# A change to a kernel

A Trainium2 kernel in Tile. Each change is traced through the code before it is run; then its result is given, and at the end why.

## The reference

~~~python
import math
import jax, jax.numpy as jnp
from jax import lax
import numpy as np
D_MODEL = 1024
BATCH = 1
SEQ = 512
DEPTH = 2
HEAD_DIM = 64
A_GROUPS = ((128, 1), (512, 4), (2048, 16))
A_HEADS_PER_GROUP = 4
A_HEADS = A_HEADS_PER_GROUP * len(A_GROUPS)
A_WIDTH = A_HEADS * HEAD_DIM
B_HEADS = D_MODEL // HEAD_DIM
B_WIDTH = B_HEADS * HEAD_DIM
N_A = DEPTH // 2
N_B = DEPTH - N_A
D_FF = 2816
CONV_W = 3
ROPE_DIM = HEAD_DIM // 4
ROPE_THETA = 500000.0
BLK = 128
EPS = 1e-6
NEG = -1e30
kernel_name = "yoco_dilated_fox_convffn_trunk"
def rms_norm(x, g):
    x32 = x.astype(jnp.float32)
    y = x32 * lax.rsqrt(jnp.mean(x32 * x32, axis=-1, keepdims=True) + EPS)
    return (y * g.astype(jnp.float32)).astype(x.dtype)
def rope_tables(T):
    pos = jnp.arange(T, dtype=jnp.float32)
    inv = ROPE_THETA ** (-jnp.arange(0, ROPE_DIM, 2, dtype=jnp.float32) / ROPE_DIM)
    ang = pos[:, None] * inv[None, :]
    return jnp.cos(ang), jnp.sin(ang)
def apply_rope(t, cos, sin):
    half = ROPE_DIM // 2
    c = cos[None, :, None, :].astype(t.dtype)
    s = sin[None, :, None, :].astype(t.dtype)
    x1 = t[..., :half]
    x2 = t[..., half:ROPE_DIM]
    return jnp.concatenate([x1 * c - x2 * s, x2 * c + x1 * s, t[..., ROPE_DIM:]], axis=-1)
def banded_attention(q, k, v, n_back):
    N, L, H, D = q.shape
    nb = L // BLK
    qb = q.reshape(N, nb, BLK, H, D)
    kb = k.reshape(N, nb, BLK, H, D)
    vb = v.reshape(N, nb, BLK, H, D)
    def with_prev(t):
        prev = jnp.pad(t[:, :-1], ((0, 0), (1, 0), (0, 0), (0, 0), (0, 0)))
        return jnp.concatenate([prev, t], axis=2)
    kc, vc = with_prev(kb), with_prev(vb)
    s = jnp.einsum('nbqhd,nbkhd->nbhqk', qb, kc).astype(jnp.float32) * (D ** -0.5)
    rel = (jnp.arange(BLK)[:, None] + BLK) - jnp.arange(2 * BLK)[None, :]
    band = (rel >= 0) & (rel <= n_back)
    has_prev = (jnp.arange(nb)[:, None, None] > 0) | (jnp.arange(2 * BLK)[None, None, :] >= BLK)
    mask = band[None] & has_prev
    s = jnp.where(mask[None, :, None], s, NEG)
    m = jnp.max(s, axis=-1, keepdims=True)
    p = jnp.exp(s - m)
    l = jnp.sum(p, axis=-1, keepdims=True)
    o = jnp.einsum('nbhqk,nbkhd->nbqhd', (p / l).astype(v.dtype), vc)
    lse = (m + jnp.log(l))[..., 0]
    return o.reshape(N, L, H, D), lse.transpose(0, 1, 3, 2).reshape(N, L, H)
def dilated_mixer(xn, w_qkv, w_o, cos, sin):
    B, T, _ = xn.shape
    qkv = xn @ w_qkv
    q, k, v = jnp.split(qkv, 3, axis=-1)
    q = apply_rope(q.reshape(B, T, A_HEADS, HEAD_DIM), cos, sin)
    k = apply_rope(k.reshape(B, T, A_HEADS, HEAD_DIM), cos, sin)
    v = v.reshape(B, T, A_HEADS, HEAD_DIM)
    G = A_HEADS_PER_GROUP
    outs, lses = [], []
    for g, (window, r) in enumerate(A_GROUPS):
        L = T // r
        Lp = -(-L // BLK) * BLK
        def gather(t):
            t = t[:, :, g * G:(g + 1) * G].reshape(B, L, r, G, HEAD_DIM)
            t = t.transpose(0, 2, 1, 3, 4).reshape(B * r, L, G, HEAD_DIM)
            return jnp.pad(t, ((0, 0), (0, Lp - L), (0, 0), (0, 0)))
        o, lse = banded_attention(gather(q), gather(k), gather(v), window // r)
        o = o[:, :L].reshape(B, r, L, G, HEAD_DIM).transpose(0, 2, 1, 3, 4).reshape(B, T, G, HEAD_DIM)
        lse = lse[:, :L].reshape(B, r, L, G).transpose(0, 2, 1, 3).reshape(B, T, G)
        outs.append(o)
        lses.append(lse)
    alpha = jax.nn.softmax(jnp.stack(lses, axis=0), axis=0)
    o = jnp.concatenate([outs[g] * alpha[g][..., None].astype(outs[g].dtype)
                         for g in range(len(A_GROUPS))], axis=2)
    return o.reshape(B, T, A_WIDTH) @ w_o
def fox_mixer(xn, w_q, w_o, k, v, c):
    B, T, _ = xn.shape
    q = (xn @ w_q).reshape(B, T, B_HEADS, HEAD_DIM)
    c_t = c.transpose(0, 2, 1)
    scale = HEAD_DIM ** -0.5
    outs = []
    for i in range(T // BLK):
        q0, q1 = i * BLK, (i + 1) * BLK
        s = jnp.einsum('bqhd,bkhd->bhqk', q[:, q0:q1], k[:, :q1]).astype(jnp.float32) * scale
        s = s + (c_t[:, :, q0:q1, None] - c_t[:, :, None, :q1])
        causal = jnp.arange(q0, q1)[:, None] >= jnp.arange(q1)[None, :]
        s = jnp.where(causal, s, NEG)
        p = jax.nn.softmax(s, axis=-1).astype(v.dtype)
        outs.append(jnp.einsum('bhqk,bkhd->bqhd', p, v[:, :q1]))
    o = jnp.concatenate(outs, axis=1)
    return o.reshape(B, T, B_WIDTH) @ w_o
def conv_ffn(xn, w_up, cw, cb, w_down):
    a = xn @ w_up
    T = a.shape[1]
    ap = jnp.pad(a, ((0, 0), (CONV_W - 1, 0), (0, 0)))
    a = sum(ap[:, j:j + T] * cw[j] for j in range(CONV_W)) + cb
    gate, val = jnp.split(a, 2, axis=-1)
    return (jax.nn.gelu(gate, approximate=True) * val) @ w_down
def setup_inputs(seed: int = 0) -> dict:
    key = jax.random.key(seed)
    ks = jax.random.split(key, 14)
    def nrm(k, shape, fan_in):
        return jax.random.normal(k, shape, jnp.float32) * fan_in ** -0.5
    return {
        "x": jax.random.normal(ks[0], (BATCH, SEQ, D_MODEL), jnp.float32),
        "norm_gains": 1.0 + 0.05 * jax.random.normal(ks[1], (DEPTH, 4, D_MODEL), jnp.float32),
        "w_qkv_a": nrm(ks[2], (N_A, D_MODEL, 3 * A_WIDTH), D_MODEL),
        "w_o_a": nrm(ks[3], (N_A, A_WIDTH, D_MODEL), A_WIDTH),
        "w_q_b": nrm(ks[4], (N_B, D_MODEL, B_WIDTH), D_MODEL),
        "w_o_b": nrm(ks[5], (N_B, B_WIDTH, D_MODEL), B_WIDTH),
        "kv_norm": 1.0 + 0.05 * jax.random.normal(ks[6], (D_MODEL,), jnp.float32),
        "w_kvf": nrm(ks[7], (D_MODEL, 2 * B_WIDTH + B_HEADS), D_MODEL),
        "b_f": 3.0 + 0.5 * jax.random.normal(ks[8], (B_HEADS,), jnp.float32),
        "w_up": nrm(ks[9], (DEPTH, D_MODEL, 2 * D_FF), D_MODEL),
        "conv_w": nrm(ks[10], (DEPTH, CONV_W, 2 * D_FF), CONV_W),
        "conv_b": 0.01 * jax.random.normal(ks[11], (DEPTH, 2 * D_FF), jnp.float32),
        "w_down": nrm(ks[12], (DEPTH, D_FF, D_MODEL), D_FF),
    }
def reference(x, norm_gains, w_qkv_a, w_o_a, w_q_b, w_o_b, kv_norm, w_kvf, b_f,
              w_up, conv_w, conv_b, w_down):
    B, T, _ = x.shape
    cos, sin = rope_tables(T)
    h = x
    k_sh = v_sh = c_sh = None
    for l in range(DEPTH):
        g = norm_gains[l]
        if l < N_A:
            mix = dilated_mixer(rms_norm(h, g[0]), w_qkv_a[l], w_o_a[l], cos, sin)
        else:
            if l == N_A:
                kvf = rms_norm(h, kv_norm) @ w_kvf
                k_sh = kvf[..., :B_WIDTH].reshape(B, T, B_HEADS, HEAD_DIM)
                v_sh = kvf[..., B_WIDTH:2 * B_WIDTH].reshape(B, T, B_HEADS, HEAD_DIM)
                log_f = jax.nn.log_sigmoid((kvf[..., 2 * B_WIDTH:] + b_f).astype(jnp.float32))
                c_sh = jnp.cumsum(log_f, axis=1)
            j = l - N_A
            mix = fox_mixer(rms_norm(h, g[0]), w_q_b[j], w_o_b[j], k_sh, v_sh, c_sh)
        h = h + rms_norm(mix, g[1])
        f = conv_ffn(rms_norm(h, g[2]), w_up[l], conv_w[l], conv_b[l], w_down[l])
        h = h + rms_norm(f, g[3])
    return h
_drawn_inputs = setup_inputs
def setup_inputs(seed=0):
    import zlib
    import numpy as np
    out = dict(_drawn_inputs(seed))
    spreads = {}
    factors = {'conv_b': 4.734}
    for name, (base, spread) in spreads.items():
        noise = np.random.default_rng([zlib.crc32(name.encode()), seed]).standard_normal(out[name].shape)
        drawn = base * np.exp(spread * noise) if base else spread * noise
        out[name] = __import__('jax').numpy.asarray(drawn.astype(out[name].dtype))
    for name, factor in factors.items():
        out[name] = (out[name] * factor).astype(out[name].dtype)
    return out
~~~

## The kernel

This version passes the check below. Parts that the changes do not touch are left out, as marked.

~~~python
from contextlib import ExitStack
from itertools import chain
import concourse.bass as bass
import concourse.tile as tile
from concourse import mybir
from concourse.masks import make_identity
from concourse._compat import with_exitstack
F32 = mybir.dt.float32
F32R = mybir.dt.float32r
BF16 = mybir.dt.bfloat16
AF = mybir.ActivationFunctionType
ALU = mybir.AluOpType
# ... lines 13 to 17 left out
DFF = 2816
NF = DFF // 128
# ... lines 20 to 22 left out
SEVEN = 4, 5, 7, 8, 10, 11, 13, 14, 16, 17, 19
ADDED = (6, 9, 12, 15, 18), (18,)
ND = NF // 2
LAST = 3
class Weights:
    def __init__(self, nc, new_raw, new_pair, pieces):
        self.nc, self.new_raw, self.new_pair, self.pieces = nc, new_raw, new_pair, pieces
        self.ahead, self.ahead_dma = 4, 2
# ... lines 31 to 67 left out
    def high_added(self):
        self.high(True)
        self.low_added()
    def split(self, n):
        while self.n_split < min(n, len(self.pieces)):
            self.high()
            self.low()
    def get(self):
        self.n_get += 1
        self.split(self.n_get + self.ahead - 1)
        return self.ready.pop(self.n_get - 1)
@with_exitstack
def trunk_kernel(ctx, tc, x, norm_gains, w_qkv_a, w_o_a, w_q_b, w_o_b, kv_norm, w_kvf, b_f,
                 w_up, conv_w, conv_b, w_down, rope, out):
    nc = tc.nc
    act, dve, pool, pe, sp = nc.scalar, nc.vector, nc.gpsimd, nc.tensor, nc.sync
# ... lines 84 to 124 left out
    dT = [tc.dram_tile([ND, 128, 2048], F32, name=f"dT{l}") for l in range(2)]
    def add_ffn(l):
        for c in range(NF):
            add_cols(w_up[l], c * 128)
            add_cols(w_up[l], DFF + c * 128)
        for j in range(ND):
# ... lines 131 to 133 left out
        add_rows(w_down[l], range(1, NF, 2))
# ... lines 135 to 156 left out
    W = Weights(nc, new_raw, lambda: t8([128, 2, 1024], F32R, name="w"), pieces)
    ctx.enter_context(tc.manual_schedule())
    h = cst.tile([128, NB, D], F32, name="h")
    def load_x(b):
        sp.dma_start(h[:, b, :], xv[b * 128:(b + 1) * 128, :])
    def load_gain(src, name):
        t = t4([128, D], name=name)
        sp.dma_start(t, bass.AP(tensor=src.tensor, offset=src.offset, ap=[[0, 128], [1, D]]))
# ... lines 165 to 168 left out
    sp.dma_start(g_row, norm_gains[0:1, 0, :])
# ... lines 170 to 183 left out
    sp.dma_start(rp, rope)
# ... lines 185 to 200 left out
    pool.affine_select(mask0[:, 0:128], mask0[:, 0:128], pattern=[[1, 128]], compare_op=ALU.is_ge,
                       fill=NEG, base=0, channel_multiplier=-1)
    pool.affine_select(mask0[:, 128:256], mask0[:, 128:256], pattern=[[-1, 128]], compare_op=ALU.is_ge,
                       fill=NEG, base=0, channel_multiplier=1)
# ... lines 205 to 239 left out
    class Mix:
# ... lines 241 to 244 left out
        def part(self, b, n, o, s, last):
# ... lines 246 to 252 left out
            elif n == 0:
# ... lines 254 to 259 left out
            r = small(1, "rs")
            dve.reciprocal(r, sd)
            for s in parts:
                dve.scalar_tensor_tensor(h[:, b, s], m[:, s], r, h[:, b, s], ALU.mult, ALU.add)
                if done is not None:
                    done(s)
    def new_xT(name):
        hi = [t8([128, 4, T], F32R, name=f"{name}h{i}") for i in range(2)]
        lo = [t8([128, 4, T], F32R, name=f"{name}l{i}") for i in range(2)]
        return hi, lo
    def transpose_in(b, xn, xT, between=None):
        pts = []
        for i in range(2):
            pt = bank([128, 4, 128], name="xt_ps")
            for k in range(4):
                pe.transpose(pt[:, k, :], xn[:, (4 * i + k) * 128:(4 * i + k + 1) * 128], ident)
            pts.append(pt)
        s = slice(b * 128, b * 128 + 128)
        for i, pt in enumerate(pts):
            if i and between is not None:
                between()
            hi, lo = xT[0][i], xT[1][i]
            act.copy(hi[:, :, s], pt)
            dve.tensor_tensor(lo[:, :, s], pt, hi[:, :, s].bitcast(F32), ALU.subtract)
    def xs(xT, kc, s):
        return xT[0][kc // 4][:, kc % 4, s], xT[1][kc // 4][:, kc % 4, s]
    def feat_mm(w, xT, o, s):
        wh, wl = (t.rearrange("p (k c) -> p k c", k=8) for t in w)
        for kc in range(KD):
            bh, bl = xs(xT, kc, s)
            mm3(o[:, s], wh[:, kc, :], wl[:, kc, :], bh, bl, kc == 0, kc == KD - 1)
    ALL, LO, HI = slice(0, 512), slice(0, 256), slice(256, 512)
    class Proj:
        def __init__(self, KC, R, get_act):
            self.KC, self.R, self.get_act = KC, R, get_act
            self.w, self.banks, self.done = {}, {}, set()
        def weight(self, kc):
            while len(self.w) <= kc:
                self.w[len(self.w)] = W.get()
            return self.w[kc]
        def step(self, kc, b, hf):
            ah, al = self.get_act(kc)
            w = self.weight(kc)
            s = slice(b * 128, b * 128 + 128)
            if kc == 0:
                self.banks[b, hf] = bank([128, 512], name="acc")
            mm3(self.banks[b, hf], ah[:, s], al[:, s], w[0][:, H2[hf]], w[1][:, H2[hf]], kc == 0, kc == self.KC - 1)
        def both(self, kc, b):
            if (kc, b) not in self.done:
# ... lines 309 to 321 stand in the diff
                    if b == 2:
                        hook()
                    for kc in range(n):
                        self.both(kc, b)
            for b in range(NB):
                for hf in range(2):
                    for i in range(self.R):
                        if b == 0 and hf == 0:
                            W.ahead = ahead + self.R - i
                        self.step(n + i, b, hf)
                    bd.half(b, hf, hf, self.banks[b, hf])
            W.ahead = 4
    class Boundary:
        order = (0, 1, 2, 3)
        narrow = False
        def __init__(self, gain_mix, gain_next, name):
            self.mix, self.gain_next, self.name = Mix(gain_mix), gain_next, name
            self.xn, self.r = {}, {}
            self.xT = None
        def half(self, i, n, hf, o):
            b = self.order[i]
            self.mix.half(b, n, hf, o)
            if n == 0:
                if i >= 2:
                    self.transpose(self.order[i - 2])
                if i >= 1:
                    self.norm(self.order[i - 1])
            else:
                self.mix.add(b)
        def norm(self, b):
            self.r[b] = rstd_h(b)
            self.xn[b] = normed(b, self.r[b], by_half(self.gain_next))
        def transpose(self, b):
            if self.xT is None:
                self.xT = new_xT(self.name)
            transpose_in(b, self.xn.pop(b), self.xT)
    class SharedBoundary(Boundary):
        order = (2, 3, 0, 1)
        def __init__(self, gain_mix, gains, name):
            super().__init__(gain_mix, None, name)
            self.gains = gains
        def half(self, i, n, hf, o):
            b = self.order[i]
            self.mix.half(b, n, hf, o)
            if (i, n) == (3, 0):
                self.transpose(self.order[1], lambda: self.norm(self.order[2]))
            elif n == 0 and i >= 1:
                self.norm(self.order[i - 1])
            if n == 1:
# ... lines 371 to 404 left out
    class Final:
# ... lines 406 to 409 left out
        def out(self, b):
            self.mix.add(b, H2, lambda s: sp.dma_start(outv[b * 128:(b + 1) * 128, s], h[:, b, s]))
# ... lines 412 to 419 left out
    def first_products(bd, n):
        bd.norm(3)
        outs = [bank([128, T], name="first") for _ in range(n)]
        ws = []
        for i, o in enumerate(outs):
            ws.append(W.get())
            feat_mm(ws[i], bd.xT, o, LO)
            if i == 0:
                bd.transpose(2)
            if i == 2:
                bd.transpose(3)
        for w, o in zip(ws, outs):
            feat_mm(w, bd.xT, o, HI)
        return outs
    def load_conv(l):
        rows = t2([44, 4, 128], name="cv_rows")
        for j in range(3):
            sp.dma_start(rows[:, j, :], conv_w[l, j].rearrange("(c p) -> c p", p=128))
        sp.dma_start(rows[:, 3, :], conv_b[l].rearrange("(c p) -> c p", p=128))
# ... lines 439 to 446 left out
    def down_sums(pairs, place, queue, lag, behind):
        live, n = [], len(pairs)
        for i in range(n + lag + behind):
            if i < n:
                l, j = pairs[i]
                a, b = place()
                live.append((a, b))
                r = w_down[l][j * 256:j * 256 + 256, :].rearrange("(c p) d -> c p d", p=128)
                sp.dma_start(a, r[0])
                sp.dma_start(b[:, 0:512], r[1, :, 512:1024])
                sp.dma_start(b[:, 512:1024], r[1, :, 0:512])
            if 0 <= i - lag < n:
                a, b = live[i - lag]
                dve.tensor_tensor(a[:, 0:512], a[:, 512:1024], a[:, 0:512], ALU.subtract)
                dve.tensor_tensor(a[:, 512:1024], b[:, 0:512], a[:, 512:1024], ALU.subtract)
                dve.tensor_tensor(b[:, 0:512], b[:, 0:512], a[:, 0:512], ALU.subtract)
                dve.tensor_tensor(b[:, 512:1024], b[:, 512:1024], b[:, 0:512], ALU.subtract)
            i -= lag + behind
            if i >= 0:
                l, j = pairs[i]
                for q, t in enumerate(live[i]):
                    queue.dma_start(dT[l][j, :, q * 1024:q * 1024 + 1024], t)
            yield
    def in_one():
# ... lines 471 to 474 left out
    def ffn(l, bd, cp, nxt, ahead):
        hD = tc.dram_tile([NF, 128, T], F32, name="hD")
        sD = tc.dram_tile([ND, 128, 256], F32, name="sD")
        hc = {}
        def taps(c, banks, between=None):
            bb = t4([128, 2, T], name="bb")
            for s, ch in ((0, c), (1, NF + c)):
# ... lines 482 to 511 left out
            dve.tensor_tensor(v[0][:, :, LO], v[0][:, :, HI], v[0][:, :, LO], ALU.subtract)
            dve.tensor_tensor(v[0][:, :, HI], v[1][:, :, HI], v[0][:, :, HI], ALU.subtract)
            yield
            dve.tensor_tensor(v[1][:, :, HI], v[1][:, :, HI], v[0][:, :, LO], ALU.subtract)
            dve.tensor_tensor(v[1][:, :, LO], v[1][:, :, LO], v[1][:, :, HI], ALU.subtract)
            yield
            for X, src in ((XA, v[0]), (XB, v[1])):
                X += [t8([128, 4, T], F32R, name="xsh"), t8([128, 4, T], F32R, name="xsl")]
                for k in (0, 2):
                    act.copy(X[0][:, k:k + 2], src[:, k:k + 2])
                    dve.tensor_tensor(X[1][:, k:k + 2], src[:, k:k + 2], X[0][:, k:k + 2].bitcast(F32), ALU.subtract)
                    yield
        halves, rest, late = {}, {}, []
        def split_pair(pair, src, n=1024):
            act.copy(pair[:, 0, :n], src)
            yield
            dve.tensor_tensor(pair[:, 1, :n], src, pair[:, 0, :n].bitcast(F32), ALU.subtract)
        def add_low(w, raw):
            act.activation(w[:, 1], raw, AF.Copy, scale=-1.0)
            pool.dma_start(w[:, 1], raw, accum_op=ALU.add)
        def sub_low(w, raw, n=1024):
            dve.tensor_tensor(w[:, 1, :n], raw, w[:, 0, :n].bitcast(F32), ALU.subtract)
        def weights_a(c):
            if c >= NF:
                return
            if c not in SEVEN:
                for i in range(2):
                    if c in ADDED[i]:
                        W.high_added()
                    else:
                        W.high()
                        W.low()
                    yield
                return
            r0, r1 = W.take(2)
            w = [t8([128, 2, 1024], F32R, name="w") for _ in range(2)]
            sa, sb = (t4([128, 1024], name="wsum") for _ in range(2))
            a11, a12, a21, a22 = r0[:, 0:512], r0[:, 512:1024], r1[:, 0:512], r1[:, 512:1024]
            act.copy(w[0][:, 0], r0)
            if c - 1 not in SEVEN:
                add_low(w[0], r0)
            dve.tensor_tensor(sa[:, 0:512], a11, a21, ALU.subtract)
            dve.tensor_tensor(sb[:, 0:512], a21, a22, ALU.add)
            yield
            dve.tensor_tensor(sa[:, 512:1024], sb[:, 0:512], a11, ALU.subtract)
            if c - 1 not in SEVEN:
                act.copy(w[1][:, 0], sa)
                add_low(w[1], sa)
            v = [t.rearrange("p s (q k c) -> p s q k c", q=2, k=4) for t in w]
# ... lines 561 to 567 stand in the diff
                act.copy(w1[:, 0], sa)
                sub_low(w0, r0)
            w = [t8([128, 2, 1024], F32R, name="w") for _ in range(2)]
            dve.tensor_tensor(sb[:, 512:1024], a12, sa[:, 512:1024], ALU.subtract)
            act.copy(w[1][:, 0, 0:512], a22)
            if c - 1 in SEVEN:
                sub_low(w1, sa)
            yield
# ... lines 576 to 583 stand in the diff
            v = [t.rearrange("p s (q k c) -> p s q k c", q=2, k=4) for t in w]
            halves[c].update(S1=v[0][:, :, 0], S4=v[0][:, :, 1], A22=v[1][:, :, 0])
            yield
        acts, one, two, raws, later2 = {}, {}, {}, {}, {}
        H = slice(0, 512), slice(512, 1024)
        a11, s1_, s3_, s2_ = (slice(i * 256, i * 256 + 256) for i in range(4))
        def pair_load(j):
            if j < ND:
                acts[j] = k = t8([128, 1024], name="dact")
                sp.dma_start(k[:, 0:512], hD[2 * j])
                sp.dma_start(k[:, s2_], hD[2 * j + 1, :, 256:512])
        def pair_sums(j):
            pair_load(j + 1)
            k = acts[j]
            dve.tensor_tensor(k[:, s3_], k[:, a11], k[:, s1_], ALU.subtract)
            dve.tensor_tensor(k[:, s1_], k[:, s1_], k[:, s2_], ALU.add)
            dve.tensor_tensor(k[:, s2_], k[:, s1_], k[:, a11], ALU.subtract)
            pool.dma_start(sD[j], k[:, s2_])
        def pair_highs(j):
            raws[j] = [*W.take(2), acts.pop(j)]
            one[j] = [t8([128, 2, 1024], F32R, name="w") for _ in range(3)]
            for w, r in zip(one[j], raws[j]):
                act.copy(w[:, 0], r)
        def pair_lows(j):
            for w, r in zip(one[j], raws.pop(j)):
                dve.tensor_tensor(w[:, 1], r, w[:, 0].bitcast(F32), ALU.subtract)
        def load_two(j):
            if j < ND:
                later2[j] = k, r4 = t4([128, 768], name="dact2"), t2([128, 512], name="dt4")
                sp.dma_start(k[:, 0:256], sD[j])
                sp.dma_start(k[:, 256:768], hD[2 * j + 1])
                sp.dma_start(r4, dT[l][j, :, 1536:2048])
        def pair_two(j):
            if j >= ND:
                return
            r1, = W.take(1)
            load_two(j + 1)
            k, r4 = later2.pop(j)
            w, ac = t8([128, 2, 1024], F32R, name="w"), t8([128, 2048], F32R, name="w")
            t4l = t2([128, 512], F32R, name="dt4l")
            act.copy(w[:, 0], r1)
            dve.tensor_tensor(k[:, 0:256], k[:, 256:512], k[:, 0:256], ALU.subtract)
            act.copy(ac[:, 1536:2048], r4)
            act.copy(ac[:, 0:768], k)
            dve.tensor_tensor(w[:, 1], r1, w[:, 0].bitcast(F32), ALU.subtract)
            dve.tensor_tensor(t4l, r4, ac[:, 1536:2048].bitcast(F32), ALU.subtract)
            dve.tensor_tensor(ac[:, 768:1536], k, ac[:, 0:768].bitcast(F32), ALU.subtract)
            av = ac[:, 0:1536].rearrange("p (s c) -> p s c", s=2)
            two[j] = (av[:, 0], av[:, 1]), (w[:, 0], w[:, 1]), (ac[:, 1536:2048], t4l)
# ... lines 633 to 661 left out
        def run(steps):
            for _ in steps:
                pass
        def down(nxt, ahead):
# ... lines 666 to 669 left out
            for j in range(1, ND - 2):
# ... lines 671 to 673 left out
                if j + 3 < ND:
# ... lines 675 to 677 left out
                elif j + 3 == ND:
# ... lines 679 to 682 left out
            for bp in range(2):
                for j in (ND - 2, ND - 1):
# ... lines 685 to 693 left out
            last = range(ND - LAST, ND)
            for j in range(2, ND - 2):
                for bp in range(2):
                    p_21(j, bp)
                if 2 <= j - 2 < ND - LAST - 2:
                    p_1(j - 2, 0)
                    p_1(j - 2, 1)
                    two.pop(j - 2)
                pair_two(j + 3)
            W.n_get += 3 * ND
            for i, b in enumerate(nxt.order):
                if ahead and i < 3:
                    W.split(W.n_split + 1)
                if b >= 2:
                    nxt.half(i, 0, 1, db[b, 1])
                    for j in range(ND - 2, ND):
                        p_21(j, b - 2)
                    nxt.half(i, 1, 0, db[b, 0])
                    for bp in range(2):
                        p_1(last[0] - 2 + i, bp)
                    if ahead and i == 1:
                        W.split(W.n_split + 1)
                    continue
                narrow = nxt.narrow and i == NB - 1
                for j in last:
                    p_11(j, b, slice(0, 256) if narrow else slice(0, 512))
                if narrow:
                    nxt.part(b, 0, db[b, 0][:, 0:256], 0)
                else:
                    nxt.half(i, 0, 0, db[b, 0])
                for j in last:
                    p_12(j, b)
                if not narrow:
                    nxt.half(i, 1, 1, db[b, 1])
                    continue
                nxt.part(b, 1, db[b, 1], 512)
                for j in last:
                    p_11(j, b, slice(256, 512))
                nxt.part(b, 2, db[b, 0][:, 256:512], 256)
        def half_mm(o, w, x, s, start):
            for k in range(4):
                mm3(o, w[:, 0, k, :], w[:, 1, k, :], x[0][:, k, s], x[1][:, k, s], start and k == 0, k == 3, True)
        def up(w, o, kcs):
            wh, wl = (t.rearrange("p (k c) -> p k c", k=8) for t in w)
            for kc in kcs:
                bh, bl = xs(xT, kc, ALL)
                mm3(o, wh[:, kc, :], wl[:, kc, :], bh, bl, kc == 0, kc == KD - 1)
        base = W.n_get
        first = first_products(bd, 4)
        xT = bd.xT
# ... lines 744 to 762 stand in the diff
                x11, x21, x22 = [(xT[0][i], xT[1][i], s) for i, s in ((0, LO), (1, LO), (1, HI))]
                if begun:
                    banks, s1, s17 = begun
                else:
                    banks = [bank([128, T], name="up") for _ in range(2)]
                    s1, s17 = (t2([128, 256], name="csum") for _ in range(2))
                s12 = t2([128, 256], name="csum")
                o1, o2, o3, o4 = banks[0][:, LO], banks[0][:, HI], banks[1][:, LO], banks[1][:, HI]
                def prod(o, a, x, start=False, w=w):
                    half_mm(o, w[a], x[0:2], x[2], start)
                def begin():
                    act.copy(s1, o1)
                    prod(o3, "S3", (*XA, HI), True)
                    dve.tensor_tensor(s17, o3, s1, ALU.add)
                    prod(o2, "S2", (*XB, HI))
                def join():
                    dve.tensor_tensor(s12, o2, s1, ALU.add)
                if begun:
                    prod(o2, "S2", (*XB, HI))
                    product()
                    join()
                    bb = taps(*before)
                else:
                    prod(o1, "A11", x11, True)
                    product()
                    bb = taps(*before, begin)
                    join()
                prod(o3, "A22", (*XB, LO))
                prod(o1, "A12", x21)
                prod(o2, "S1", (*XA, LO))
                next(steps, None)
                glu(before[0], bb)
                next(steps, None)
                if c + 1 in SEVEN:
                    next(steps, None)
                dve.tensor_tensor(o4, o2, s17, ALU.add)
                if c + 1 in SEVEN:
                    begun = ([bank([128, T], name="up") for _ in range(2)],
                             *(t2([128, 256], name="csum") for _ in range(2)))
                    b1, b3 = (o[:, LO] for o in begun[0])
                    prod(b1, "A11", x11, True, halves[c + 1])
                    act.copy(begun[1], b1)
                    prod(b3, "S3", (*XA, HI), True, halves[c + 1])
                else:
                    begun = W.get(), bank([128, T], name="up")
                    up(*begun, range(4))
                prod(o2, "S4", x22)
                if c + 1 not in SEVEN:
                    next(steps, None)
                dve.tensor_tensor(o3, o3, s12, ALU.add)
                if c + 1 in SEVEN:
                    late.pop()()
                    dve.tensor_tensor(begun[2], b3, begun[1], ALU.add)
                else:
                    next(steps, None)
                dve.tensor_tensor(o2, o2, s1, ALU.add)
            else:
                banks = [bank([128, T], name="up") for _ in range(1 if begun else 2)]
                if begun:
                    w, first = begun
                    banks = [first, *banks]
                for s in range(2):
                    if s == 0 and begun:
                        up(*begun, range(4, KD))
# ... lines 827 to 834 stand in the diff
                        next(steps, None)
                        glu(before[0], bb)
                        if c >= NF - 2:
                            pair_highs(c - NF + 2)
                            pair_sums(c - NF + 3)
                    next(steps, None)
                    for _ in range(3):
                        next(extra, None)
            if c + 1 not in SEVEN or c + 2 in SEVEN:
                run(steps)
            before = c, banks
            if c == NF - 3:
                pair_sums(0)
        post(*before, lambda: pair_lows(1))
        pair_highs(2)
        pair_sums(3)
        pair_lows(2)
        product()
        pool.dma_start(hD[NF - 1], hc.pop(NF - 1))
        down(nxt, ahead)
        W.ahead = 4
    st0 = sml.tile([128, 4, 8], F32, tag="st0", name="st0", bufs=1)
    st = sml.tile([128, 3, 4, 8], F32, tag="st", name="st", bufs=1)
    xT = new_xT("xa")
    xP = new_xT("xp")
    xn = {}
    def by_fourth(a, spec="p k (l r) -> p k r l"):
        return a.rearrange(spec, r=4)
    def reorder(*blocks):
        for i in range(2):
            for b in blocks:
                for part in range(2):
                    src = by_fourth(xT[part][i][:, :, b * 128:b * 128 + 128])
                    dst = xP[part][i].rearrange("p k (r l) -> p k r l", r=4)[:, :, :, b * 32:b * 32 + 32]
                    pool.tensor_copy(dst, src.bitcast(F32))
    def ax(g, b, kc):
        return xs(xP if g else xT, kc, slice(b * 128, b * 128 + 128))
    qks, qkT, PT, V = {}, {}, {}, {}
    def qk_post(g, b, o):
        if b == 0:
            qks[g] = t8([128, 4, 8, HD], name=f"qk{g}")
        qk = qks[g][:, b]
        act.copy(qk.rearrange("p a d -> p (a d)"), o)
        tu = t2([128, 2, 8, 16], name="tu")
        rb = 4 * min(g, 1) + b
        c2 = rp[:, rb, None, 0:16].to_broadcast([128, 8, 16])
        s_lo = rp[:, rb, None, 16:24].to_broadcast([128, 8, 8])
        s_hi = rp[:, rb, None, 24:32].to_broadcast([128, 8, 8])
        pool.tensor_tensor(tu[:, 0], qk[:, :, 0:16], c2, ALU.mult)
# ... lines 884 to 886 left out
    def qk_transpose(g, b):
# ... lines 888 to 899 left out
    def scores(g, b):
# ... lines 901 to 938 left out
    def stat_out():
        sp.dma_start(sd.rearrange("(b p) c -> p b c", p=128), st0)
    def stat_in():
        sp.dma_start(st[:, 0], sd.rearrange("(l r) c -> l r c", r=4))
# ... lines 943 to 993 left out
    def v_proj0(between):
        banks = []
        ws = [[t.rearrange("p (k c) -> p k c", k=4) for t in W.get()] for _ in range(2)]
        for b in range(4):
            if b % 2 == 0:
                banks.append(bank([128, 2, 256], name="v_ps"))
            for kc in range(KD):
                wh, wl = ws[kc // 4]
                ah, al = ax(0, b, kc)
                mm3(banks[b // 2][:, b % 2, :], ah, al, wh[:, kc % 4, :], wl[:, kc % 4, :],
                    kc == 0, kc == KD - 1)
            if b == 1:
                V[0] = t4([128, 4, 256], name="V0")
            if b % 2:
                act.copy(V[0][:, b - 1:b + 1, :], banks[b // 2])
                for f in between[b // 2]:
                    f()
    def later(f, *a):
        return lambda: f(*a)
    L = later
    W.ahead = 1
# ... lines 1015 to 1030 left out
    xn[0] = normed(0, rstd_shared(0), gain0)
    W.split(1)
    transpose0(0, L(W.split, 2))
    qk0(0, 0)
    W.high()
    r1 = rstd_h(1, W.low)
    qk0(0, 1)
    W.high()
    xn[1] = normed(1, r1, gain0)
    W.low()
    qk0(0, 2)
    transpose0(1)
    qk0(0, 3)
    norm0(2)
    qk_post(0, 0, qk_banks[0])
    qk0(1, 0, 1, 2)
    transpose0(2)
    dve.tensor_reduce(same, ident.rearrange("p (a c) -> p c a", c=4), axis=mybir.AxisListType.X, op=ALU.add)
    dve.tensor_scalar(same, same, -NEG, NEG, ALU.mult, ALU.add)
    dve.tensor_tensor(mask2.rearrange("p (a c) -> p a c", c=4),
                      mask0[:, 128:256].rearrange("p (a c) -> p a c", c=4),
                      same[:, None, :].to_broadcast([128, 32, 4]), ALU.add)
    norm0(3)
    qk0(1, 3)
    qk_post(0, 1, qk_banks[1])
    reorder(0, 1)
    qk0(2, 0, 1)
    transpose0(3)
    qk0(2, 2, 3)
    W.split(5)
    qk_post(0, 2, qk_banks[2])
    qk0(3, 0, 1, 2, 3)
    W.ahead = 4
    W.split(6)
    qk_post(0, 3, qk_banks[3])
    sums = down_sums([(1, 6), (1, 7)], in_two, sp, 1, 3)
    next(sums)
    reorder(2, 3)
    def wide_proj(g, name, post, between):
        banks = [bank([128, T], name=name) for _ in range(4)]
        for s in range(4):
            w = W.get()
            wh, wl = (t.rearrange("p (k c) -> p k c", k=2) for t in w)
            for b in range(4):
                for k in range(2):
                    kc = 2 * s + k
                    ah, al = ax(g, b, kc)
                    mm3(banks[b], ah, al, wh[:, k, :], wl[:, k, :], kc == 0, kc == KD - 1)
                if s == 3:
# ... lines 1080 to 1093 stand in the diff
        [L(p_transpose, 0, 0)],
        [L(scores, 0, 2), L(scores, 0, 3), L(p_transpose, 0, 1), L(next, sums)],
        [L(p_transpose, 0, 2), L(next, sums)],
        [stat_out, L(p_transpose, 0, 3), L(next, sums)]])
    wide_proj(2, "qk_ps", qk_post, [
        [L(qk_transpose, 1, 0), L(qk_transpose, 1, 1), L(next, sums)],
        [L(qk_transpose, 1, 2), L(scores, 1, 0), L(scores, 1, 1)],
        [L(qk_transpose, 1, 3), L(p_transpose, 1, 0)],
        [L(scores, 1, 2), L(scores, 1, 3), L(p_transpose, 1, 1), stat_in]])
    W.ahead = 3
    wide_proj(1, "v_ps", v_post, [
        [L(qk_transpose, 2, 0), L(qk_transpose, 2, 1), L(p_transpose, 1, 2)],
        [L(qk_transpose, 2, 2), L(qk_transpose, 2, 3), L(scores, 2, 0), L(scores, 2, 1), L(p_transpose, 1, 3)],
        [L(scores, 2, 2), L(scores, 2, 3), L(p_transpose, 2, 0)],
        [factors, L(p_transpose, 2, 1), L(p_transpose, 2, 2), L(p_transpose, 2, 3)]])
    for g in range(2):
        for pr in range(2):
            pv(g, pr)
    weigh(0, 0)
    weigh(0, 1)
    combine(0, 0)
    pv(2, 0)
    pv(2, 1)
    weigh(1, 0)
    combine(0, 1)
    weigh(1, 1)
    combine(1, 0)
    weigh(2, 0)
    combine(1, 1)
    weigh(2, 1)
    rows = load_conv(0)
    grow = t2([16, 128], name="g_rows")
    sp.dma_start(grow[0:8, :], kv_norm.rearrange("(k p) -> k p", p=128))
    sp.dma_start(grow[8:16, :], norm_gains[1, 0].rearrange("(k p) -> k p", p=128))
    gcol = sml.tile([128, 16], F32, tag="gcol", name="gcol", bufs=1)
    cp = []
    def late():
        combine(2, 0)
        combine(2, 1)
        cp.append(conv_columns(rows))
        pg = bank([128, 16], name="g_ps")
        pe.transpose(pg, grow, ident[:16, :16])
        dve.tensor_copy(gcol, pg)
    bd = Boundary(load_gain(norm_gains[0, 1], "gain01"), load_gain(norm_gains[0, 2], "gain02"), "xb")
    Proj(6, 4, lambda kc: (OT[kc // 2][:, 0, kc % 2, :], OT[kc // 2][:, 1, kc % 2, :])).finish(bd, 4, late)
    wf = t2([128, 8, 16], name="wf")
    sp.dma_start(wf, w_kvf[:, 2048:2064].rearrange("(k p) c -> p k c", p=128))
    wfp = sml.tile([128, 8, 48], F32R, tag="wfp", name="wfp", bufs=1)
    dve.memset(wfp[:, :, 16:32].bitcast(F32), 0.0)
    dve.tensor_copy(wfp[:, :, 0:16], wf)
    dve.tensor_tensor(wfp[:, :, 32:48], wf, wfp[:, :, 0:16].bitcast(F32), ALU.subtract)
    bfc = sml.tile([16, 1], F32, tag="bfc", name="bfc", bufs=1)
    sp.dma_start(bfc, b_f.rearrange("(p o) -> p o", o=1))
    bd2 = SharedBoundary(load_gain(norm_gains[0, 3], "gain03"), gcol, "xk")
    ffn(0, bd, cp[0], bd2, 4)
# ... lines 1149 to 1209 left out
    down1 = down_sums([(1, j) for j in range(6)], in_two, pool, 1, 0)
# ... lines 1211 to 1214 left out
    W.ahead = 1
    for sp_, b in [(sp_, b) for b in bd2.order for sp_ in (0, 2)]:
# ... lines 1217 to 1222 left out
        if (sp_, b) == (0, second[0]):
            bd2.transpose(second[1])
            W.ahead = 3
        if b in second:
            W.split(min(W.n_split + 1, W.n_get + W.ahead))
# ... lines 1228 to 1231 left out
    next(down1)
    cks = {}
    def load_ck(j):
        t = t4([128, 2, T], name="ck")
        s = cd[2 * j:2 * j + 2, :]
        sp.dma_start(t, bass.AP(tensor=s.tensor, offset=s.offset, ap=[[0, 128], [T, 2], [1, T]]))
# ... lines 1238 to 1257 left out
    def q_low(j):
# ... lines 1259 to 1264 left out
        queue = sp if 0 < j < 7 else pool
# ... lines 1266 to 1269 left out
    for c in range(8):
# ... lines 1271 to 1276 left out
        if 1 <= c <= 5:
            next(gate)
        if c in (0, 1):
            next(down1)
        if c == 6:
            sp.dma_start(cd, c8)
# ... lines 1283 to 1288 left out
    for s in range(4):
        values(banks, value_weight(), s, range(4))
        next(down1, None)
        if s == 0:
            W.ahead = 2
# ... lines 1294 to 1296 left out
        elif s == 1:
            q_part(0, 2)
        elif s == 2:
# ... lines 1300 to 1306 left out
    def f_bias(j, i):
# ... lines 1308 to 1312 left out
        pool.affine_select(bias[:, :, n - 128:n], bias[:, :, n - 128:n], pattern=[[0, 2], [-1, 128]],
                           compare_op=ALU.is_ge, fill=NEG, base=0, channel_multiplier=1)
# ... lines 1315 to 1383 left out
    po = Proj(8, 4, lambda kc: (OTb[kc // 2][:, 0, kc % 2, :], OTb[kc // 2][:, 1, kc % 2, :]))
    wo = W.n_get + 7
    fill = [(kc, b) for b in range(2) for kc in range(4)]
    W.ahead, W.ahead_dma = 1, 1
    for i in range(3):
        q_part(1, i)
        if i == 0:
            W.split(W.n_get + 1)
    f_bias(0, 0)
    N = len(units)
    pv_next = 0
    for n in range(N + 3):
        live = n < N
        if live:
            j, i = units[n]
            if i == 0 and j + 1 < 8:
                load_ck(j + 1)
            s = f_scores(j, i)
        if 1 <= n <= N:
            f_norm(*units[n - 1])
        if live:
            f_exp(j, i, s)
            if n + 1 < N:
                f_bias(*units[n + 1])
            if i == 1:
                q_low(j + 1)
                if 2 <= j < 6:
                    W.minus()
                    W.low_added()
            if i == 2 and j < 2 or (j, i) >= (6, 2):
                W.low()
            if i == 3 and j:
                f_out_low(j - 1)
            q_part(j + 1 + (i > 0), (i + 3) % 4)
        if 2 <= n < N + 2:
            f_transpose(*units[n - 2])
        if n >= N + 3 - len(fill):
            po.both(*fill[n - N - 3 + len(fill)])
        if n % 4 == 2 or n == N:
            while pv_next < n - 2:
                ju, iu = units[pv_next]
                pv_next += 1
                f_pv(ju, iu)
                if iu == 3:
                    f_out_high(ju)
        if live and i == 0:
            q_high(j + 1)
        if live and (i == (j < 2) if j < 6 else (j, i) >= (6, 1) and W.n_split < wo + 4):
            W.high()
    f_out_low(7)
# ... lines 1434 to 1440 stand in the diff
_OUTS = [((1, 512, 1024), "float32")]
def _rope_table():
    import numpy as np
    inv = np.float32(500000.0) ** (-np.arange(0, 16, 2, dtype=np.float32) / np.float32(16))
    ang = np.arange(T, dtype=np.float32)[:, None] * inv.astype(np.float32)[None, :]
    c, s = np.cos(ang), np.sin(ang)
    t = np.concatenate([c, c, -s, s], axis=1).astype(np.float32)
    n = np.arange(T)
    g1 = n.reshape(128, 4).T.reshape(-1)
    return np.ascontiguousarray(t[np.concatenate([n, g1])].reshape(8, 128, 32).transpose(1, 0, 2))
def kernel(**inputs):
    import numpy as _np
    import concourse.bacc as _bacc
    import concourse.tile as _tile
    from concourse import mybir as _mybir
    from concourse.bass_utils import run_bass_kernel_spmd as _run
    nc = _bacc.Bacc("TRN2", target_bir_lowering=False, num_devices=1)
    arrays, args = {}, []
    vals = [(name, _np.ascontiguousarray(inputs[name])) for name in _INS] + [("rope", _rope_table())]
    for name, a in vals:
        arrays[f"in_{name}_dram"] = a
        args.append(nc.dram_tensor(f"in_{name}_dram", a.shape, _mybir.dt.from_np(a.dtype), kind="ExternalInput").ap())
    for i, (shape, dtype) in enumerate(_OUTS):
        dt = _mybir.dt.from_np(_np.dtype(dtype))
        args.append(nc.dram_tensor(f"out_{i}_dram", shape, dt, kind="ExternalOutput").ap())
    with _tile.TileContext(nc) as tc:
        trunk_kernel(tc, *args)
    r = _run(nc, [arrays], core_ids=[0])
    return r.results[0]["out_0_dram"]
~~~

## The check

Each version is built for the chip and then run in the instruction-level simulator with its race detector on. The run must end, and the outputs must be finite and agree with the reference within bounds. A version can fail by a data race, a semaphore race, a deadlock, NaN or inf, wrong values, a read of memory that it has not written, or a refusal by the build. The simulator fills memory that was never written with NaN and refuses most reads of bytes that still belong to an earlier tile. Tile gives a tile its slot at its first write; tiles of one tag take their slots in the order in which the code first writes them, while other ready work may be reordered; a deadlock over slots is found when the kernel is built.

## Change 1, to the kernel above

~~~diff
--- before.py
+++ after.py
@@ -309,13 +309,14 @@
                 self.done.add((kc, b))
                 for hf in range(2):
                     self.step(kc, b, hf)
-        def finish(self, bd, ahead, hook=None):
+        def finish(self, bd, ahead, hook=None, steps=iter(())):
             n = self.KC - self.R
             if hook is None:
                 for kc in range(n):
                     for b in range(NB):
                         self.both(kc, b)
                     self.w[kc] = None
+                    next(steps, None)
             else:
                 self.weight(n - 1)
                 for b in range(NB):
@@ -561,7 +562,7 @@
             halves[c] = dict(A11=v[0][:, :, 0], A12=v[0][:, :, 1], S3=v[1][:, :, 0], S2=v[1][:, :, 1])
             rest[c] = w, r0, a12, a22, sa, sb
         def weights_b(c):
-            if c not in SEVEN:
+            if c not in rest:
                 return
             (w0, w1), r0, a12, a22, sa, sb = rest.pop(c)
             if c - 1 in SEVEN:
@@ -576,8 +577,6 @@
             act.copy(w[0][:, 0], sb)
             if c - 1 in SEVEN:
                 late.append(lambda: sub_low(w[0], sb))
-            elif c == SEVEN[0]:
-                sub_low(w[0], sb)
             else:
                 add_low(w[0], sb)
             sub_low(w[1], a22, 512)
@@ -744,19 +743,20 @@
         extra = sums_in()
         next(extra)
         post(0, first[0:2])
+        next(extra)
         post(1, first[2:4])
         W.ahead = 1
-        W.split(base + 8)
+        W.split(base + 7)
+        W.high_added()
         steps = iter(())
         begun = None
         before = None
         for c in range(2, NF):
             if c == NF - 4:
                 pair_load(0)
-            if c == NF - 3:
-                sums = down_sums([(l, ND - 1), (1, 8 + l)], in_one, pool, 1, 0)
-                next(sums)
             steps = chain(steps, weights_b(c + 1), weights_a(c + 2))
+            if c + 2 == SEVEN[0]:
+                steps = chain(steps, weights_b(c + 2))
             if c in SEVEN:
                 w = halves.pop(c)
                 W.n_get += 2
@@ -827,8 +827,6 @@
                         begun = None
                     else:
                         up(W.get(), banks[s], range(KD))
-                    if c == NF - 2:
-                        next(sums)
                     if s == 0 and before:
                         product()
                         bb = taps(*before, (lambda: pair_lows(0)) if c == NF - 1 else None)
@@ -1080,14 +1078,14 @@
                     post(g, b, banks[b])
             for f in between[s]:
                 f()
-            next(down0)
+            next(down0, None)
     def v_post(g, b, o):
         if b == 0:
             for i in (1, 2):
                 V[i] = t4([128, 4, 256], name=f"V{i}")
         act.copy(V[1][:, b, :], o[:, 0:256])
         dve.tensor_copy(V[2][:, b, :], o[:, 256:512])
-    down0 = down_sums([(0, j) for j in range(10)], in_one, sp, 1, 1)
+    down0 = down_sums([*[(0, j) for j in range(ND)], (1, 8)], in_one, sp, 1, 1)
     v_proj0([[L(qk_transpose, 0, 0), L(qk_transpose, 0, 1)],
              [L(qk_transpose, 0, 2), L(qk_transpose, 0, 3), L(scores, 0, 0), L(scores, 0, 1), L(next, sums)]])
     wide_proj(1, "qk_ps", qk_post, [
@@ -1434,7 +1432,7 @@
     W.ahead, W.ahead_dma = 4, 2
     cp = conv_columns(load_conv(1))
     bd = Boundary(load_gain(norm_gains[1, 1], "gain11"), load_gain(norm_gains[1, 2], "gain12"), "xc")
-    po.finish(bd, 4)
+    po.finish(bd, 4, steps=down_sums([(1, 9), (1, 10)], in_one, pool, 2, 0))
     ffn(1, bd, cp, Final(load_gain(norm_gains[1, 3], "gain13")), 0)
 _INS = ["x", "norm_gains", "w_qkv_a", "w_o_a", "w_q_b", "w_o_b", "kv_norm", "w_kvf", "b_f",
         "w_up", "conv_w", "conv_b", "w_down"]
~~~

### Trace

1. The hunks in the diff's order.
- `Proj.finish` gains `steps=iter(())`, with `next(steps, None)` once per `kc` on the path without a hook.
- `weights_b` is gated on `if c not in rest` in place of `SEVEN`.
- `weights_b` drops the `c == SEVEN[0]` case, so the low part of `w[0]` for chunk 4 now comes from `add_low` (an ACT activation and an accumulating pool DMA).
- In `ffn`, one `next(extra)` moves in between the two `post` calls. `W.split(base + 8)` becomes `W.split(base + 7)` and `W.high_added()`.
- The `down_sums([(l, ND - 1), (1, 8 + l)], in_one, pool, 1, 0)` of `ffn` is removed, with its `next(sums)` at c == NF - 3. `weights_b(c + 2)` is chained when c + 2 == 4.
- The `next(sums)` at c == NF - 2 is removed.
- `wide_proj` now calls `next(down0, None)`. `down0` grows from 10 pairs to `ND` pairs plus (1, 8).
- The last `po.finish` gets `steps=down_sums([(1, 9), (1, 10)], in_one, pool, 2, 0)`.

2. The `finish` hunk. `po = Proj(8, 4, ...)`, so n = 8 - 4 = 4, and the hook is None. That gives four `next` calls. The generator runs `range(2 + 2 + 0)`, four bodies.
- i=0 loads (1,9).
- i=1 loads (1,10).
- i=2 sums and stores (1,9), since i - 2 = 0.
- i=3 sums and stores (1,10).

The count is exact. The default `iter(())` is empty, so sharing it between calls is harmless. The first `Proj(6, 4)` passes the hook `late` and takes the other branch. Both stores stand ahead of `ffn(1)`. The pool queue by itself does not order these stores before the reads of dT, but Tile tracks the dT writes and reads and places the semaphore waits. This hunk closes.

3. The `weights_b` gate. Is chunk 4 processed once, and before use? At c=2 the chain is `weights_b(3)`, `weights_a(4)`, `weights_b(4)`. Generator bodies run lazily.
- `weights_b(3)` finds 3 not in `rest` and returns.
- `weights_a(4)` sets `rest[4]` before it finishes, and `weights_b(4)` then pops it.
- c + 1 = 3 is not in SEVEN, so `run(steps)` drains the chain within c=2.

At c=3 `weights_b(4)` finds nothing and returns, and `weights_a(5)` follows. At c=4 `weights_b(5)` finds `rest[5]`. For a middle trip, c=9: `weights_b(10)` finds the entry that `weights_a(10)` made at c=8. Chunk 6 is not in SEVEN and never enters `rest`. The gate closes.

4. `add_low(w[0], sb)` for chunk 4. `act.activation(w[:, 1], raw, AF.Copy, scale=-1.0)` reads `w`... In fact it reads `raw`, here `sb`, and writes -sb's negated source into the low half, then `pool.dma_start(w[:, 1], raw, accum_op=ALU.add)` adds `raw`. Correction: taken literally that would give zero up to F32R rounding. The low half becomes round(-raw), and adding raw gives raw - round(raw), which is the wanted low part. Accumulate during DMA belongs to the software queue on GpSimd, as the Trainium skill's DMA page states, and `pool` is that queue. The page also warns that an accumulate must not overlap another access of its destination. The activation writes `w[:, 1]` first and the products read it later, both edges tracked by Tile. `sb` is complete: `sb[:, 512:1024]` is written by the DVE line before the copy. This closes.

5. `next(extra)` between the posts. `sums_in` reads `xT`. `first_products` has run `bd.transpose(2)` and `bd.transpose(3)`, so all blocks are written. One more early step leaves fewer for the `for _ in range(3): next(extra, None)` calls, which have a default. The beginning of `sums_in` is left out. Its printed tail has two yields plus four in the loop, so two plain `next` calls cannot exhaust it. This closes.

6. `W.split(base + 7)` then `W.high_added()`. Four pieces are taken by `first_products`, and c=2 and c=3 use base+4 to base+7. Split to base + 7 and one more piece gives base + 8 pieces in total, the same as before. The bodies of `high` and `low_added` are left out. `high_added` calls `self.high(True)` and then `self.low_added()`, a pair also used in `weights_a`. The piece count agrees. The t8 slot total with chunk 4's second pair allocated earlier cannot be formed from the printed lines.

7. `down0`. `ND = NF // 2` = 11, so the list has 11 + 1 = 12 pairs. With lag 1 and behind 1 the loop is `range(12 + 1 + 1)`, 14 bodies. How many times is it advanced? `next(down0, None)` stands inside `for s in range(4)` of `wide_proj`. `wide_proj` is called three times: (1, "qk_ps"), (2, "qk_ps") and (1, "v_ps"). That makes 12 calls. Before the change there were 10 pairs, so `range(12)`, and 12 plain `next` calls fitted exactly.

By hand:
- i=0 loads (0,0).
- i=1 loads (0,1) and sums (0,0).
- i=2 loads (0,2), sums (0,1) and stores (0,0).
- i=6 loads (0,6), sums (0,5) and stores (0,4).
- i=11, the twelfth call, loads (1,8), sums index 10 = (0,10), and stores index 9 = (0,9).

Bodies i=12 (store (0,10), sum (1,8)) and i=13 (store (1,8)) are never reached.

8. Is the generator advanced anywhere else before `ffn(0)`? From the definition of `down0` to `ffn(0, bd, cp[0], bd2, 4)` every top-level line is printed, and none drains it. The `sums` calls in the `between` lists advance another generator, for (1,6) and (1,7). The helpers left out are unchanged. In the passing version the 12 plain calls had to find 12 bodies, so a helper with an undefaulted call there would have raised StopIteration. The default `None` guards against too many calls and does nothing for too few.

9. Who else writes `dT[0][10]`? The removed `down_sums([(l, ND - 1), (1, 8 + l)], ...)` with l=0 was that writer. `down1` covers (1,0) to (1,5), `sums` (1,6) and (1,7), and the new `steps` (1,9) and (1,10). So dT[0][10] and dT[1][8] have no printed writer.

10. Who reads it? `load_two(j)` for j < ND does `sp.dma_start(r4, dT[l][j, :, 1536:2048])`, and `pair_two` carries it on to j + 1 = 10. `pair_two(j)` then copies `r4` into `ac` and subtracts, and `two[10]` feeds the last products of `down`. Lines 131 to 133 of `add_ffn` are left out, so which weight pieces also come from dT is not shown. The `load_two` read in `ffn(0)` alone is enough: j=10 reads 128 x 512 fp32 that no instruction wrote. In `ffn(1)`, dT[1][8] repeats it.

11. Weighing. The other hunks close, apart from slot pressure that cannot be summed. The missing stores are certain on every schedule, because the instructions are never emitted. The first consequence is the DMA read of the unwritten DRAM tile rows in `ffn(0)`. The NaN result is the alternative face of the same fault. The forecast is a read of memory that was never written.

Verdict before the run: it reads memory that it has not written, or goes out of bounds (chance of passing: 4 in 100).

### Result

The version produced NaN or inf.

~~~text
NonfiniteError: dT0_75 has 65536 nan elements, 100%
~~~

## Trying a fix

Steps 7 to 10 found it: 12 advances for 14 bodies. The message's `dT0_75` and 65536 = 128 × 512 elements fit a read of dT[0][10], likely. The repair must run bodies 12 and 13, which also store dT[1][8], before `ffn(0)`.

~~~diff
--- before.py
+++ after.py
@@ -1105,4 +1105,6 @@
         [L(scores, 2, 2), L(scores, 2, 3), L(p_transpose, 2, 0)],
         [factors, L(p_transpose, 2, 1), L(p_transpose, 2, 2), L(p_transpose, 2, 3)]])
+    for _ in down0:
+        pass
     for g in range(2):
         for pr in range(2):
~~~

The drain runs body 12 (stores (0, 10), sums (1, 8)) and body 13 (stores (1, 8)), so both lists of `dT` are complete before `ffn`. Neither body allocates a tile. They do hold the last two pairs' slots a little longer, and the vector engine waits for a load just issued; the last use of `xP` in that projection should leave room. A hidden slot deadlock in `ffn`, around the earlier second pair of chunk 4, is the smaller doubt, since the run got that far. Chance of passing: 85 in 100.

The patched version passed the check.

The pass confirms that draining `down0` before `ffn(0)` suffices in the simulator; the patched version was not run on a chip. It cures the fault: the two missing stores are now emitted. It gives up the spacing of the last two bodies between projection steps; an advance between the later `pv` or `weigh` calls would be another place, untested. "so both lists of `dT` are complete before `ffn`" is exact only per layer: the first `steps` store comes after `ffn(0)`. "The repair must run bodies 12 and 13" before `ffn(0)` is too strict: body 12 has to come before the first read of dT[0][10] in `ffn(0)`, which the passing version did from inside `ffn`, and body 13 only before the reads of dT[1][8] in `ffn(1)`. The try's words on the slots and on `xP` rest on `in_one`, which is left out; only the pass speaks for them.

## Why change 1 failed

The deciding rule is the code's count: a generator body that is never advanced emits no instruction, and no error follows. Before the change, the removed `down_sums` in `ffn` ran its three bodies on one `next` at NF - 3 and two at NF - 2, which wrote both pairs. The NaN fill is the checker's rule. A chip would be harmed too (not run): it would use whatever DRAM held.

The trace in hindsight. The cause was right; the trace forecast it as a read of unwritten memory, and the run reports it as NaN, which step 11 named as the other face. Step 7 decided it, with steps 9 and 10. Step 5 took the printed tail with its six yields to be `sums_in`, whose `def` is left out, and step 6 left the t8 slots open. The patched version keeps both of those hunks unchanged, so its pass settles them together for the simulator, though no run tested either alone. The second missing pair, (1, 8), is the same fault and is cured by the last body of the drain.

To carry over. When work is moved into a generator advanced by hand, recount its bodies (pairs plus lag plus behind) against every `next` that reaches it. A generator that is advanced too few times raises nothing, whether by `next(g)` or by `next(g, None)` (the default only hides calls beyond the end), and the last stores are what goes missing.
